# A change to a kernel

A Trainium2 kernel in Tile. Each change is traced through the code before it is run; then its result is given, and at the end why.

## The inputs

From the reference program:

~~~python
D_MODEL = 1024
BATCH = 1
SEQ = 256
DEPTH = 1
ATT_HEADS = 8
HEAD_DIM = 64
ATT_WIDTH = ATT_HEADS * HEAD_DIM
MOBA_BLOCK = 256
MOBA_TOPK = 3
Q_CHUNK = 64
ATT_SCALE = 1.0 / math.sqrt(HEAD_DIM)
SSM_WIDTH = D_MODEL // 2
SSM_GROUP = 16
SSM_GROUPS = SSM_WIDTH // SSM_GROUP
SSM_STATE = 64
DT_MIN = 1e-3
DT_MAX = 1e-1
D_FF = 2816
N_ADA = 9
EPS = 1e-6
NEG = -1e30
IN_SPLITS = [ATT_WIDTH, 2 * ATT_WIDTH, 3 * ATT_WIDTH, 3 * ATT_WIDTH + SSM_WIDTH,
             3 * ATT_WIDTH + SSM_WIDTH + D_MODEL]
IN_COLS = 3 * ATT_WIDTH + SSM_WIDTH + 2 * D_MODEL
kernel_name = "hybrid_moba_s5_macaron_adaln"
_first_inputs = setup_inputs
_narrow_inputs = setup_inputs
~~~

The reference program's inputs, by name, type and shape:

~~~text
x: float32 [1, 256, 1024]
c: float32 [1, 1024]
w_ada: float32 [1, 1024, 9216]
b_ada: float32 [1, 9216]
norm_ffn1: float32 [1, 1024]
w_ffn1_in: float32 [1, 1024, 5632]
w_ffn1_out: float32 [1, 2816, 1024]
norm_mix: float32 [1, 1024]
w_in: float32 [1, 1024, 4096]
lam_re: float32 [1, 32, 64]
lam_im: float32 [1, 32, 64]
log_dt: float32 [1, 32]
ssm_b_re: float32 [1, 32, 64, 16]
ssm_b_im: float32 [1, 32, 64, 16]
ssm_c_re: float32 [1, 32, 16, 64]
ssm_c_im: float32 [1, 32, 16, 64]
ssm_d: float32 [1, 512]
w_glu: float32 [1, 512, 512]
b_glu: float32 [1, 512]
w_br_att: float32 [1, 512, 1024]
w_br_ssm: float32 [1, 512, 1024]
w_out: float32 [1, 1024, 1024]
norm_ffn2: float32 [1, 1024]
w_ffn2_in: float32 [1, 1024, 5632]
w_ffn2_out: float32 [1, 2816, 1024]
norm_final: float32 [1024]
~~~

## The kernel

This version passes the check below. Parts that the changes do not touch are left out, as marked.

~~~python
import math
from collections import deque
from contextlib import ExitStack
import concourse.bass as bass
import concourse.tile as tile
from concourse import mybir
from concourse._compat import with_exitstack
from concourse.masks import make_identity
F32 = mybir.dt.float32
F32R = mybir.dt.float32r
I32 = mybir.dt.int32
AF = mybir.ActivationFunctionType
ALU = mybir.AluOpType
S = 256
D = 1024
FF = 2816
KD = D // 128
NPAIR = FF // 256
HEADS = 8
SCALE = 0.125
EPS = 1e-6
MAGIC = 12582912.0
NC4 = S // 4
NRAW = 4
LATE = 6
NSPLIT = 5
AHEAD = 4
FILL_DELAY = 4
PUMP = 1
MIX_ADA = (0, 0, 1, 1, 1, 1, 1, 1, 1, 1, 1, 1, 1, 1)
HOLD = 3
RAWS = 2
KTILES = 7
WARM = (10, 0, 2, 2, 4)
HOOKS = ((3, 6, 7, 9), (6, 9, 10, 11))
ORDERED = 2
E_ = mybir.EngineType
MAN = None
STREAMED = ("h_hi", "h_lo", "big0", "big1", "ssm_L", "ssm_Pr", "ssm_Pi")
FILL = (
# ... lines 41 to 46 left out
PADW = 32
WN = 128
@with_exitstack
def kernel_body(ctx, tc, T, out):
    nc = tc.nc
    parts = {}
    def part(name):
        parts[name] = ctx.enter_context(tc.tile_pool(name=name, bufs=1))
        return parts[name]
    part("const")
    place = {}
    for i in range(5):
        for t in (STREAMED if i == 0 else ()) + (f"a{i}",):
            place[t] = f"str{i}"
        for t in FILL[i] if i < 4 else ():
            place[t] = f"fill{i}"
    part("str0").tile([128, PAD0 // 4], F32, name="pad0")
# ... lines 64 to 68 left out
    part("wts").tile([128, PADW // 4], F32, name="padw")
    place.update(w_hi="wts", w_lo="wts")
    pool = part("pool")
    class Const:
        def tile(self, shape, dt, name):
            return parts[place.get(name, "const")].tile(shape, dt, name=name)
    const = Const()
    psum = ctx.enter_context(tc.tile_pool(name="psum", bufs=1, space=bass.MemoryType.PSUM))
    def bank(i):
        return psum.tile([128, 512], F32, tag=f"bank{i}", name=f"bank{i}")
    def sb(tag, shape, dt=F32, bufs=1, name=None):
        return parts[place.get(tag, "pool")].tile(shape, dt, tag=tag, name=name or tag, bufs=bufs)
    x, w_ada, w_in = T["x"], T["w_ada"][0], T["w_in"][0]
    NFF = FF // 128
    raw_items = []
    quanta = []
    def add_unit(view, srcs, halves):
        raw_items.append(("w", view, srcs))
        for f in halves:
            quanta.append((len(raw_items) - 1, f))
    def in_unit(w, c0):
        add_unit(
            [KD, 256], [(slice(None), w[:, c0:c0 + 256].rearrange("(k p) c -> p k c", p=128))],
            [lambda r: r[:, :, 0:128], lambda r: r[:, :, 128:256]],
        )
    def two_unit(w, c0, c1):
        add_unit(
            [KD, 256],
            [(slice(128 * i, 128 * i + 128), w[:, c:c + 128].rearrange("(k p) c -> p k c", p=128))
             for i, c in enumerate((c0, c1))],
            [lambda r: r[:, :, 0:128], lambda r: r[:, :, 128:256]],
        )
    def row_unit(w, k0):
        add_unit(
            [2, D], [(slice(None), w[k0 * 128:(k0 + 2) * 128, :].rearrange("(k p) c -> p k c", p=128))],
            [lambda r: r[:, 0:1, :], lambda r: r[:, 1:2, :]],
        )
    def ada_unit(v, j):
        raw_items.append(("a", [2, D], [(
            slice(None),
            w_ada[j * 256:(j + 1) * 256, v * D:(v + 1) * D].rearrange("(k p) c -> p k c", p=128),
        )], v, j))
    def ada_block(b):
        raw_items.append(("b", [KD, 256], [
            (slice(128 * n, 128 * n + 128),
             w_ada[:, v * D + b * 128:v * D + (b + 1) * 128].rearrange("(k p) c -> p k c", p=128))
            for n, v in enumerate((1, 0))
        ]))
    def ffn_plan(first):
        if first:
            pairs = [(first,)] + [(j, j + 1) for j in range(first + 1, NFF, 2)]
            outs = [2, 2, 4] + [2] * (len(pairs) - 3)
        else:
            pairs = [(j, j + 1) for j in range(0, NFF, 2)]
            outs = [0] + [2] * (len(pairs) - 1)
        plan, o = [], 0
        for p, n in zip(pairs, outs):
            plan.append(("in", p))
            for _ in range(min(n, NFF - HOLD - o)):
                plan.append(("out", o))
                o += 1
# ... lines 130 to 133 left out
    def ffn_units(w_gu, w_down, first, spread):
# ... lines 135 to 144 left out
        for kind, a in ffn_plan(first) + [("out", o) for o in range(NFF - HOLD, NFF)]:
            if kind == "in":
                if len(a) == 2:
                    units.append(lambda a=a: in_unit(w_gu, a[0] * 128))
                    units.append(lambda a=a: in_unit(w_gu, FF + a[0] * 128))
                else:
                    units.append(lambda a=a: two_unit(w_gu, a[0] * 128, FF + a[0] * 128))
            elif a % 2 == 0:
                units.append(lambda a=a: row_unit(w_down, a))
        total, put, room = len(spread), 0, len(units) - 5
        for n, u in enumerate(units):
            u()
            while put < total and put * room < total * (n + 1):
                ada_unit(*spread.popleft())
                put += 1
    ffn_units(T["w_ffn1_in"][0], T["w_ffn1_out"][0], KTILES, [(v, j) for v in (2, 4, 3) for j in range(4)])
    mix_ada = deque((v, j) for v in (5, 7, 6) for j in range(4))
    def mix_sprinkle(n=1):
        for _ in range(n):
            if mix_ada:
                ada_unit(*mix_ada.popleft())
    def quarter_units(w, n):
        for j in range(n):
            add_unit(
                [4, 512], [(slice(None), w[:, j * 512:(j + 1) * 512].rearrange("(k p) c -> p k c", p=128))],
                [lambda r: r[:, :, 0:256], lambda r: r[:, :, 256:512]],
            )
    def v_units():
        for j in range(2):
            add_unit(
                [4, 512], [(slice(None), w_in[j * 512:(j + 1) * 512, 1024:1536].rearrange("(k p) c -> p k c", p=128))],
                [lambda r: r[:, 0:2, :], lambda r: r[:, 2:4, :]],
            )
# ... lines 178 to 198 left out
    held = {}
    def load():
        while state["loaded"] < len(raw_items):
# ... lines 202 to 204 left out
            ring = held.setdefault(own, [])
            size = 4 if own else NRAW
            if len(ring) >= size and ring[-size] not in done:
                break
            ring.append(i)
            if own:
                slot, src = item[1] % 4, item[2]
                fc = src.shape[2]
                if slot < 2:
                    r = [sb(f"a{1 + 2 * slot + n}", [128, 1, fc]) for n in range(2)]
                    for n in range(2):
                        nc.sync.dma_start(out=r[n], in_=src[:, n:n + 1, :])
                else:
                    g = sb(f"ssm_G{slot - 2}", [128, 2, fc])
                    nc.sync.dma_start(out=g, in_=src)
                    r = [g[:, n:n + 1, :] for n in range(2)]
            else:
                a, b = item[1]
                r = sb("raw", [128, 2048], bufs=NRAW)[:, 0:a * b].rearrange("p (a b) -> p a b", a=a)
# ... lines 224 to 227 left out
    def consume_ada(i):
# ... lines 229 to 233 left out
        for k in range(2):
            cs = csil[:, 2 * j + k, 0:1]
            if j == 0 and k == 0:
                nc.vector.tensor_scalar(a, r[:, k, :], cs, None, op0=ALU.mult)
            else:
                nc.vector.scalar_tensor_tensor(out=a, in0=r[:, k, :], scalar=cs, in1=a, op0=ALU.mult, op1=ALU.add)
        if j == 3:
            ada_done(v)
    def finish(i):
        done.add(i)
        load()
    def run_ada(i):
        while i < len(raw_items) and raw_items[i][0] == "a" and i not in done:
            consume_ada(i)
            finish(i)
            i += 1
    def split_hi(k):
        i, view = quanta[k]
        r = view(raw_tiles[i])
        a, b = r.shape[1:]
        hi = sb("w_hi", [128, 1024], F32R, bufs=NSPLIT)[:, 0:a * b].rearrange("p (a b) -> p a b", a=a)
        nc.scalar.copy(hi, r)
        state["split"] += 1
        return k, r, hi
    def split_lo(k, r, hi):
        i = quanta[k][0]
        a, b = r.shape[1:]
        lo = sb("w_lo", [128, 1024], F32R, bufs=NSPLIT)[:, 0:a * b].rearrange("p (a b) -> p a b", a=a)
        nc.vector.tensor_tensor(out=lo, in0=r, in1=hi.bitcast(F32), op=ALU.subtract)
        split_tiles[k] = (hi, lo)
        if k + 1 == len(quanta) or quanta[k + 1][0] != i:
            raw_tiles.pop(i)
            finish(i)
            run_ada(i + 1)
    def ensure_split(q):
        while state["split"] <= min(q, len(quanta) - 1) and quanta[state["split"]][0] in raw_tiles:
            split_lo(*split_hi(state["split"]))
    def fill(force=False):
        if pe_fill and (force or pe_fill[0][0] <= state["q"]):
            pe_fill.popleft()[1]()
    def nextq(ahead=AHEAD):
        q = state["q"]
        state["q"] += 1
        ensure_split(q + ahead)
        assert q in split_tiles
        return split_tiles.pop(q)
    def mm3(o, st, mv, first, last):
        nc.tensor.matmul(o, st[0], mv[0], start=first, stop=False)
        nc.tensor.matmul(o, st[0], mv[1], start=False, stop=False)
        nc.tensor.matmul(o, st[1], mv[0], start=False, stop=last)
    rows = [const.tile([n, 128], F32, name=f"rows{i}") for i, n in enumerate((8, 80, 56))]
# ... lines 285 to 291 left out
    def small_loads():
        r0 = 0
        for nm in ("lam_re", "lam_im"):
            nc.gpsimd.dma_start(out=rows[2][r0:r0 + 16, :], in_=T[nm][0].rearrange("(i g) p -> i (g p)", g=2))
            r0 += 16
        for nm, n in (("norm_mix", 8), ("norm_ffn2", 8), ("ssm_d", 4), ("b_glu", 4)):
            nc.gpsimd.dma_start(out=rows[2][r0:r0 + n, :], in_=T[nm].rearrange("o (k p) -> (o k) p", p=128))
            r0 += n
        nc.gpsimd.dma_start(out=ldt2, in_=T["log_dt"].rearrange("o (i g) -> (o g) i", g=2))
    ones = const.tile([128, 128], F32, name="ones")
    nc.vector.memset(ones, 1.0)
    one1 = ones[:, 0:1]
    mhalf = const.tile([128, 2], F32, name="mhalf")
    nc.vector.memset(mhalf, -0.5)
    ident = const.tile([128, 128], F32, name="ident")
    make_identity(nc, ident)
    csil = const.tile([128, KD, 32], F32, name="csil")
    nc.gpsimd.memset(csil, 0.0)
    xT = const.tile([128, KD, S], F32, name="xT")
    ldt2 = const.tile([2, 16], F32, name="ldt2")
    sel = const.tile([2, 2, 64], F32, name="sel")
    cols0 = const.tile([128, 80], F32, name="cols0")
    cols = const.tile([128, 56], F32, name="cols")
    bada = cols0[:, 0:72].rearrange("p (v k) -> p v k", k=KD)
    ldt = const.tile([128, 16], F32, name="ldt")
    norm_cols = {1: cols0[:, 72:80], 4: cols[:, 32:40], 7: cols[:, 40:48]}
    hbglu = const.tile([128, 4], F32, name="hbglu")
    dq = const.tile([128, 16], F32, name="dq")
    lam_r, lam_i = cols[:, 0:16], cols[:, 16:32]
    def small_inputs():
        p = bank(7)
        nc.tensor.transpose(p[:, 0:56], rows[2], ident[0:56, 0:56])
        nc.tensor.matmul(p[:, 64:80], sel.rearrange("k a b -> k (a b)"), ldt2, start=True, stop=True)
        nc.vector.tensor_copy(cols, p[:, 0:56])
        nc.vector.tensor_copy(ldt, p[:, 64:80])
        nc.vector.tensor_scalar(hbglu, cols[:, 52:56], 0.5, None, op0=ALU.mult)
        dv = dq.rearrange("p (j n) -> p j n", n=4)
        for n in range(4):
            nc.scalar.copy(dv[96:128, :, n], cols[32 * n:32 * n + 32, 48:52])
    ada = {v: const.tile([128, KD], F32, name=f"ada{v}") for v in range(9)}
    def ada_cols(v, p, ks):
        o, b, g = ada[v][:, ks], bada[:, v, ks], norm_cols[v][:, ks] if v in norm_cols else None
        if len(p.shape) == 3:
            o, b, g = (z if z is None else z.rearrange("p (q n) -> p q n", n=2) for z in (o, b, g))
        if v in norm_cols:
            nc.vector.scalar_tensor_tensor(out=o, in0=p, scalar=1.0, in1=b, op0=ALU.add, op1=ALU.add)
            nc.vector.tensor_tensor(out=o, in0=o, in1=g, op=ALU.mult)
        else:
            nc.vector.tensor_tensor(out=o, in0=p, in1=b, op=ALU.add)
            if v % 3 == 2:
                nc.vector.tensor_scalar(o, o, 0.5, None, op0=ALU.mult)
    def spacer():
        p = bank(state["bank"])
        nc.tensor.transpose(p[:, 0:8], rows[0], ident[0:8, 0:8])
    def ada_done(v):
        a = acc.pop(v)
        def sums():
            p = bank(state["bank"])
            for q in range(4):
                nc.tensor.matmul(
                    p[32 * q:32 * q + 32, 0:256], ones[:, 0:32], a[:, q * 256:(q + 1) * 256], start=True, stop=True,
                    tile_position=(0, 32 * q),
                )
            rs = sb("ada_rows", [128, 256])
            nc.scalar.copy(rs, p[:, 0:256])
            pe_fill.appendleft((state["q"] + 1, lambda: turn_rows(rs)))
        def turn_rows(rs):
            p = bank(state["bank"])
            for n in range(2):
                nc.tensor.transpose(p[:, n * 128:n * 128 + 128], rs[:, n * 128:(n + 1) * 128], ident)
            ada_cols(v, p[:, 0:256].rearrange("p (n q c) -> p q n c", n=2, q=4)[:, :, :, 0], slice(0, KD))
            pe_fill.append((state["q"] + 2, spacer))
        pe_fill.append((state["q"] + FILL_DELAY, sums))
# ... lines 365 to 378 left out
    def ada_block_cols(b):
        a = block_sb.pop(b)
        p = bank(7)
        for n in range(2):
            nc.tensor.matmul(p[:, n:n + 1], a[:, n * 128:(n + 1) * 128], one1, start=True, stop=True)
        ks = slice(b, b + 1)
        ada_cols(1, p[:, 0:1], ks)
        ada_cols(0, p[:, 1:2], ks)
    def rstd_of(sums):
        r = sb("rstd", [128, 4], bufs=2)
        nc.vector.tensor_scalar(r[:, 0:2], sums, 1.0 / D, EPS, op0=ALU.mult, op1=ALU.add)
        nc.gpsimd.tensor_tensor(out=r[:, 2:4], in0=r[:, 0:2], in1=mhalf, op=ALU.pow)
        return r[:, 2:4]
    def rstd_rows(r, p):
        dg = sb("diag", [128, S])
        nc.vector.tensor_tensor(
            out=dg.rearrange("p (t c) -> p t c", t=2), in0=ident.unsqueeze(1).to_broadcast([128, 2, 128]),
            in1=r.unsqueeze(2).to_broadcast([128, 2, 128]), op=ALU.mult,
        )
        nc.tensor.matmul(p[:, 0:S], ones, dg, start=True, stop=True)
        return p[:, 0:S]
    def new_h():
        return sb("h_hi", [128, KD, S], F32R), sb("h_lo", [128, KD, S], F32R)
    def make_h(h, l, rb, ks):
        A, B = ada[3 * l + 1], ada[3 * l]
        pend = []
        def low():
            k, t = pend.pop(0)
            nc.vector.scalar_tensor_tensor(
                out=h[1][:, k, :], in0=t, scalar=B[:, k:k + 1], in1=h[0][:, k, :].bitcast(F32),
                op0=ALU.add, op1=ALU.subtract,
            )
# ... lines 411 to 421 left out
    def hk(h, k):
        return h[0][:, k, :], h[1][:, k, :]
    def tile_b(o, w, h, nk, c0=0):
        hi, lo = w
        for k in range(nk):
            mm3(o, (hi[:, k, c0:c0 + 128], lo[:, k, c0:c0 + 128]), hk(h, k), k == 0, k == nk - 1)
    def out_banks():
        bs = [bank(4 + j) for j in range(4)]
        return [bs[j // 2][:, (j % 2) * S:(j % 2) * S + S] for j in range(KD)]
    def proj_mm(ob, w, a, j, first, last):
        mm3_o = ob[j]
        wj = (w[0][:, 0, j * 128:(j + 1) * 128], w[1][:, 0, j * 128:(j + 1) * 128])
        nc.tensor.matmul(mm3_o, wj[0], a[0], start=first and j % 2 == 0, stop=False)
        nc.tensor.matmul(mm3_o, wj[0], a[1], start=False, stop=False)
        nc.tensor.matmul(mm3_o, wj[1], a[0], start=False, stop=last and j % 2 == 1)
    def tail_group(g, ob, ws, acts, gate):
        js = (2 * g, 2 * g + 1)
        for n in range(HOLD):
            for j in js:
                proj_mm(ob, ws[n], acts[n], j, False, n == HOLD - 1)
        def add():
            for j in js:
                nc.vector.scalar_tensor_tensor(
                    out=xT[:, j, :], in0=ob[j], scalar=gate[:, j:j + 1], in1=xT[:, j, :], op0=ALU.mult, op1=ALU.add
                )
        return add
    def add_to(o, a):
        nc.vector.tensor_tensor(out=o, in0=o, in1=a, op=ALU.add)
    def square(g, sq):
        nc.scalar.activation(sq, xT[:, 2 * g:2 * g + 2, :], AF.Square)
    def token_sums(p, parts, first=True, last=True):
        for n, z in enumerate(parts):
            for t in range(2):
                nc.tensor.matmul(
                    p[:, t:t + 1], z[:, t * 128:(t + 1) * 128], one1, start=(first and n == 0 and t == 0),
                    stop=(last and n == len(parts) - 1 and t == 1),
                )
        return p[:, 0:2]
    def proj_tail(ob, ws, acts, gate, each):
        sq = sb("h_lo", [128, KD // 2, 2, S])
        for g in range(KD // 2):
            tail_group(g, ob, ws, acts, gate)()
            each(g)
            square(g, sq[:, g])
            if g == 2:
                add_to(sq[:, 0], sq[:, 1])
                add_to(sq[:, 0], sq[:, 2])
        add_to(sq[:, 0], sq[:, 3])
        return lambda: [sq[:, 0, n, :] for n in range(2)]
    def final_tail(ob, ws, acts, gate, each):
        total, sq = sb("silu", [128, 2, S]), sb("act_f", [128, 2, S])
        for g in range(2):
            tail_group(g, ob, ws, acts, gate)()
            square(g, sq if g else total)
            each(g)
        add_to(total, sq)
        with tc.manual_schedule():
            p = bank(2)
            for g in range(2, 4):
                add = tail_group(g, ob, ws, acts, gate)
                if g == 3:
                    token_sums(p, [total[:, n, :] for n in range(2)], True, False)
                add()
                sq = sb(f"a{g}", [128, 2, S])
# ... lines 486 to 489 left out
                if g == 2:
                    last = sq
            r = rstd_of(token_sums(p, [sq[:, n, :] for n in range(2)], False, True))
            each(2)
            each(3)
        return r
    XW = S + 2
    def raw_rows(l, first_tag):
        A, B = ada[3 * l + 1], ada[3 * l]
# ... lines 499 to 506 left out
        def each(g):
            for n in range(2):
                j = 2 * g + n
                hi, lo = xg[g][:, n, 0, 0:S], xg[g][:, n, 1, 0:S]
                nc.scalar.activation(hi, xT[:, j, :], AF.Copy, scale=A[:, j:j + 1])
                stt(lo, xT[:, j, :], A[:, j:j + 1], hi.bitcast(F32), ALU.mult, ALU.subtract)
        return xg, each
    def raw_pair(xg, bs, ahead=AHEAD, mid=None, late=None):
        w = [nextq(ahead)]
        if mid:
            mid()
        w.append(nextq(ahead))
        for k in range(KD):
            if late and k == LATE:
                late()
            for (hi, lo), b in zip(w, bs):
                x_hi, x_lo = xg[k // 2][:, k % 2, 0], xg[k // 2][:, k % 2, 1]
                mm3(b[:, 0:XW], (hi[:, k, :], lo[:, k, :]), (x_hi, x_lo), k == 0, k == KD - 1)
    turn = ExitStack()
    def act_tile(g):
        return sb(f"a{g % 5}", [128, 2, 2, S], F32R)
    def ffn_evac(dst, pg, pu, f):
        hi, lo = dst[:, :, 0, :], dst[:, :, 1, :]
        nc.scalar.activation(f, pg, AF.Silu)
        nc.vector.tensor_tensor(out=f, in0=f, in1=pu, op=ALU.mult)
        nc.scalar.copy(hi, f)
        nc.vector.tensor_tensor(out=lo, in0=f, in1=hi.bitcast(F32), op=ALU.subtract)
    def evac_tile(g):
        return sb(("silu", "act_f")[g % 2], [128, 2, S])
    def ffn(h, gate, first, step, each, prepare=None, raw=None, final=False):
        acts = {}
        ng = 0 if first else 4
        raws = 0 if first else 2 * RAWS
        if first:
            pb = [bank(b) for b in range(first)]
            for kb in range(KD):
                order = ExitStack()
                if kb < ORDERED:
                    order.enter_context(tc.manual_schedule(engines=MAN))
                w = [nextq(1), nextq(0)]
                for n in range(2):
                    his, los = (z[:, 0] for z in w[n])
                    passes = ((his, 0), (his, 1), (los, 0))
                    for m in range(first * 3):
                        b, y = (m % first, m // first) if kb < ORDERED else divmod(m, 3)
                        if m % 3 == 0:
                            i = n * first + m // 3
# ... lines 554 to 558 left out
                        nc.tensor.matmul(
                            pb[b][:, n * S:(n + 1) * S], z[:, b * 128:(b + 1) * 128], h[hl][:, kb, :],
                            start=(kb == 0 and n == 0 and y == 0), stop=(kb == KD - 1 and n == 1 and y == 2),
                        )
                order.close()
            for b in range(first):
                if b % 2 == 0:
                    at, ev = act_tile(ng), evac_tile(ng)
                    ng += 1
                d = at[:, b % 2:b % 2 + 1]
                p3 = pb[b].rearrange("p (a b) -> p a b", a=2)
                ffn_evac(d, p3[:, 0:1, :], p3[:, 1:2, :], ev[:, b % 2:b % 2 + 1, :])
                acts[b] = (d[:, 0, 0, :], d[:, 0, 1, :])
        ob = None
        for kind, a in ffn_plan(first):
            if kind == "in":
                if a[0] < raws:
                    at = act_tile(ng)
                    ng += 1
                    raw(a[0] // 2, at)
                    for i, j in enumerate(a):
                        acts[j] = (at[:, i, 0, :], at[:, i, 1, :])
                    continue
                pg, pu = bank(0), bank(1)
                for p in (pg, pu):
                    for n in range(len(a)):
                        tile_b(p[:, n * S:(n + 1) * S], nextq(), h, KD)
                        step()
                at = act_tile(ng)
                ng += 1
                n = len(a)
                g3, u3 = (p.rearrange("p (a b) -> p a b", a=2)[:, 0:n, :] for p in (pg, pu))
                ffn_evac(at[:, 0:n], g3, u3, evac_tile(ng)[:, 0:n, :])
                for i, j in enumerate(a):
                    acts[j] = (at[:, i, 0, :], at[:, i, 1, :])
            else:
                if ob is None:
                    ob = out_banks()
# ... lines 597 to 600 left out
        while pe_fill:
            fill(True)
        ws = [nextq(ahead=NSPLIT - 1 - i) for i in range(HOLD)]
        each = each()
        if not final:
            turn.enter_context(tc.manual_schedule())
        return (final_tail if final else proj_tail)(
            ob, ws, [acts[NFF - HOLD + i] for i in range(HOLD)], gate, each
        )
    P16 = [128, 16]
    ssm = {}
    prep_ok = [True]
    def small(name, shape=P16):
        return const.tile(list(shape), F32, name=name)
    scr_n = iter(range(1000))
    def tt(o, a, b, op):
        nc.vector.tensor_tensor(out=o, in0=a, in1=b, op=op)
    def stt(o, a, s, b, op0, op1):
        nc.vector.scalar_tensor_tensor(out=o, in0=a, scalar=s, in1=b, op0=op0, op1=op1)
    def ts1(o, a, s0, op0, s1=None, op1=None):
        if op1 is None:
            nc.vector.tensor_scalar(o, a, s0, None, op0=op0)
        else:
            nc.vector.tensor_scalar(o, a, s0, s1, op0=op0, op1=op1)
    def scratch(n):
        return [const.tile(P16, F32, name=f"scr{next(scr_n)}") for _ in range(n)]
    def exp_exact(o, a):
        t, k, r, p = scratch(4)
        ts1(r, a, 88.0, ALU.min, -87.0, ALU.max)
        yield
        ts1(t, r, 1.0 / math.log(2.0), ALU.mult, MAGIC, ALU.add)
# ... lines 632 to 649 left out
    PI_A = 3.140625
    PI_B = 0.0009670257568359375
    PI_C = 6.277114152908325e-07
# ... lines 653 to 684 left out
    def together(*gens):
        gens = list(gens)
        while gens:
            for g in list(gens):
                if next(g, gens) is gens:
                    gens.remove(g)
                else:
                    yield
    def cmul(o_r, o_i, a_r, a_i, b_r, b_i, tmp):
        tt(o_r, a_r, b_r, ALU.mult)
        tt(tmp, a_i, b_i, ALU.mult)
        yield
        tt(o_i, a_r, b_i, ALU.mult)
        tt(o_r, o_r, tmp, ALU.subtract)
        yield
        tt(tmp, a_i, b_r, ALU.mult)
        tt(o_i, o_i, tmp, ALU.add)
        yield
    def csq(o_r, o_i, a_r, a_i):
        t, = scratch(1)
        tt(t, a_i, a_i, ALU.mult)
        stt(o_i, a_r, 2.0, a_i, ALU.mult, ALU.mult)
        tt(o_r, a_r, a_r, ALU.mult)
        tt(o_r, o_r, t, ALU.subtract)
    b_buf = sb("kT", [128, 3, 16, 16])
    b_raw, ptmp = [b_buf[:, 0], b_buf[:, 1]], b_buf[:, 2]
    pc_buf = sb("qT", [128, 4, 16, 16])
    pcs = [[pc_buf[:, 2 * i], pc_buf[:, 2 * i + 1]] for i in range(2)]
    c_raw = [sb(n, [128, 4, 2, 64]) for n in ("ssm_Pr", "ssm_Pi")]
    def ssm_loads():
        for i, nm in enumerate(("ssm_b_re", "ssm_b_im")):
            nc.sync.dma_start(out=b_raw[i], in_=T[nm][0].rearrange("(i g) p c -> (g p) i c", g=2))
        for i, nm in enumerate(("ssm_c_re", "ssm_c_im")):
            nc.sync.dma_start(out=c_raw[i][:, :, 0, :], in_=T[nm][0].rearrange("(j g) c p -> (g c) j p", g=8))
            nc.gpsimd.tensor_copy(c_raw[i][:, :, 1, :], c_raw[i][:, :, 0, :])
    def bc(a, n):
        return a.unsqueeze(2).to_broadcast([128, 16, n])
    Gp = [sb(f"big{i}", [128, 16, 4, 2, 16]) for i in range(2)]
    def ssm_prep():
# ... lines 724 to 755 left out
        R = sb("ssm_R", [128, 16, NC4])
        yield
        yield
        nc.scalar.copy(R, bc(mag, NC4))
        nc.gpsimd.memset(R[:, :, 0:1], 0.0)
        ssm["R"] = R
        yield
        pw = pcs
        def place(dst, tau, srcs):
            for d, s in zip(dst, srcs):
                for g in range(2):
                    nc.scalar.copy(d[64 * g:64 * g + 64, :, tau, g, :], s[64 * g:64 * g + 64])
# ... lines 768 to 782 left out
        for i in range(2):
# ... lines 784 to 789 left out
            for g in range(2):
                rs = slice(64 * g, 64 * g + 64)
                for d in (Cc[i][rs], Cm[i][rs, :, g, :]):
                    nc.scalar.activation(d, pv[rs, :, g, :], AF.Copy, scale=-1.0 if i else 1.0)
            yield
        G = [sb(f"ssm_G{i}", [128, 16, 128]) for i in range(2)]
        for i in range(2):
            for q in range(4):
# ... lines 798 to 806 left out
                yield
        ssm["G"] = G
        p = bank(2)
        for j in range(4):
# ... lines 811 to 826 left out
        L = ssm_L
        pq = p.rearrange("p (i c) -> p i c", c=32)
        k0 = sb("ssm_U", [128, 16, 32])
        hi = slice(96, 128)
        tt(k0[hi], ident[hi, 96:128].unsqueeze(1).to_broadcast([32, 16, 32]),
           dq[hi].unsqueeze(2).to_broadcast([32, 16, 32]), ALU.mult)
        tt(k0[hi], k0[hi], pq[hi], ALU.add)
        for t0 in range(4):
            rs = slice(32 * t0, 32 * t0 + 32)
            for t1 in range(t0, 4):
                s = 3 - (t1 - t0)
                src = k0[hi] if s == 3 else pq[32 * s:32 * s + 32]
                nc.scalar.copy(L[rs, :, t1, :], src)
        ssm["L"] = L
        yield
        H = [sb(f"big{i}", [128, 16, 4, 2, 16]) for i in range(2)]
# ... lines 843 to 847 left out
        for n in range(4):
# ... lines 849 to 862 left out
            yield
        ssm["H"] = H
        E = [(si, co)]
        e_r, e_i = co, si
        for n in range(2):
            n_r, n_i = small(f"e{n}r"), small(f"e{n}i")
            csq(n_r, n_i, e_r, e_i)
            e_r, e_i = n_r, n_i
        Pr = sb("ssm_Pr", [128, 16, NC4])
        Pi = sb("ssm_Pi", [128, 16, NC4])
        tm = Cm[0].rearrange("p i g c -> p i (g c)")
        nc.gpsimd.memset(Pr[:, :, 0:1], 1.0)
        nc.gpsimd.memset(Pi[:, :, 0:1], 0.0)
        yield
        k = 1
        while k < NC4:
            yield from cmul(Pr[:, :, k:2 * k], Pi[:, :, k:2 * k], Pr[:, :, 0:k], Pi[:, :, 0:k],
                 bc(e_r, k), bc(e_i, k), tm[:, :, 0:k])
            k *= 2
            if k < NC4:
                n_r, n_i = small(f"e{k}kr"), small(f"e{k}ki")
                csq(n_r, n_i, e_r, e_i)
                e_r, e_i = n_r, n_i
            yield
        ssm["P"] = (Pr, Pi)
    dist = const.tile([128, S], F32, name="dist")
    def attn_consts():
        di = sb("h_t", [128, S], I32, bufs=3)
        nc.gpsimd.iota(di, pattern=[[-1, S]], base=128, channel_multiplier=1)
        nc.vector.tensor_copy(dist, di)
        nc.gpsimd.affine_select(
            out=dist, in_=dist, compare_op=ALU.is_ge, fill=1.0e32, base=128,
            pattern=[[-1, S]], channel_multiplier=1,
        )
    def prepare(kb, i):
        at = HOOKS[kb == 1]
        if i == at[0]:
            ada_block_mm(kb)
        if i == at[1]:
            ada_block_cols(kb)
            make_h(h, 0, rb0, (kb,))
        if i == at[2]:
            ensure_split(2 * kb)
        if i == at[3]:
            ensure_split(2 * kb + 1)
        if i > 2 and kb > 1:
            pump(1, True)
    start = ExitStack()
    start.enter_context(tc.manual_schedule())
    warm_p = bank(6)
    def warm(n):
        for _ in range(n):
            nc.tensor.matmul(warm_p[:, 0:WN], ones, ones[:, 0:1].to_broadcast([128, WN]), start=True, stop=True)
    warm(WARM[0])
    nc.scalar.activation(const.tile([128, 1], F32, name="act0"), one1, AF.Silu)
# ... lines 918 to 920 left out
    ss = const.tile([128, 2], F32, name="ss0")
    xb = [bank(j) for j in range(4)]
    def x_copy(j, engine):
        engine(xT[:, 2 * j:2 * j + 2, :].rearrange("p a b -> p (a b)"), xb[j])
    for t in range(2):
        nc.scalar.activation(sb("ssm_L", [128, D]), xn[t], AF.Square, accum_out=ss[:, t:t + 1])
        for k in range(KD):
            c0 = (k % 2) * S + t * 128
            nc.tensor.transpose(xb[k // 2][:, c0:c0 + 128], xn[t][:, k * 128:(k + 1) * 128], ident)
        warm(WARM[1 + t])
    x_copy(0, nc.vector.tensor_copy)
    r0 = rstd_of(ss)
    for j in range(1, 4):
        x_copy(j, nc.scalar.copy)
    colp = bank(7)
    nc.tensor.transpose(colp[:, 0:80], rows[1], ident[0:80, 0:80])
    nc.vector.tensor_copy(cols0, colp[:, 0:80])
    ada_block_mm(0)
    warm(WARM[3])
    rbp = rstd_rows(r0, bank(4))
    rb0 = sb("at_bias", [128, S])
    nc.vector.tensor_copy(rb0, rbp)
    h = new_h()
    w0 = split_hi(0)
    ada_block_cols(0)
    warm(WARM[4])
    make_h(h, 0, rb0, (0,))
    split_lo(*w0)
    ensure_split(1)
    small_loads()
    nc.gpsimd.memset(sel, 1.0)
    nc.gpsimd.affine_select(
        out=sel, in_=sel, compare_op=ALU.is_equal, fill=0.0, base=0, pattern=[[-1, 2], [0, 64]], channel_multiplier=1
    )
    Cm = [sb(f"v{i}", [128, 16, 2, 16]) for i in range(2)]
    ssm_L = sb("ssm_L", [128, 16, 4, 32])
    for g in Gp + Cm + [ssm_L]:
        nc.gpsimd.memset(g, 0.0)
    start.close()
    prep = ssm_prep()
    def step1():
        fill()
        pump(PUMP)
    def pump(n, early=False):
        for _ in range(n):
            if prep_ok[0] or not early:
                next(prep, None)
    xg = []
    def raw_start(l, first_tag):
        g, f = raw_rows(l, first_tag)
        xg[:] = g
        return f
    def scaled(o, p, rb, bias, c):
        nc.vector.tensor_tensor(out=o, in0=p[:, 0:S], in1=rb, op=ALU.mult)
        nc.vector.tensor_copy(bias[:, c:c + 1], p[:, S:S + 1])
    def norm_pair(total, b, bs):
        rb, p = sb("at_bias", [128, S]), bank(b)
        r = rstd_of(token_sums(p, total()))
        dg = sb("diag", [128, S])
        def mid():
            nc.vector.tensor_tensor(
                out=dg.rearrange("p (t c) -> p t c", t=2), in0=ident.unsqueeze(1).to_broadcast([128, 2, 128]),
                in1=r.unsqueeze(2).to_broadcast([128, 2, 128]), op=ALU.mult,
            )
        def late():
            nc.tensor.matmul(p[:, 256:512], ones, dg, start=True, stop=True)
            nc.scalar.copy(rb, p[:, 256:512])
        raw_pair(xg, bs, 2, mid, late)
        turn.close()
        return rb
    total = ffn(h, ada[2], KTILES, step1, lambda: raw_start(1, 2), prepare=prepare)
    qT = sb("qT", [128, 4, S])
    qb = sb("rawb", [128, 8])
    pairs = [[bank(0), bank(1)], [bank(4), bank(5)], [bank(6), bank(7)]]
    raw_pair(xg, pairs[0], 2)
    rb = norm_pair(total, 2, pairs[1])
    for _ in prep:
        pass
    kT = sb("kT", [128, 4, S])
    attn_consts()
    def raw_evac(n):
        for c in range(2):
            j = 2 * n + c
            t = sb("act_f", [128, 2, S])[:, c, :]
            scaled(t, pairs[n][c], rb, qb, j)
            nc.scalar.activation((qT, kT)[j // 4][:, j % 4, :], t, AF.Identity, bias=qb[:, j:j + 1])
    raw_evac(0)
    raw_pair(xg, pairs[2])
    raw_evac(1)
    pairs.append([bank(0), bank(1)])
    raw_pair(xg, pairs[3])
    raw_evac(2)
    raw_evac(3)
    h = new_h()
    make_h(h, 1, rb, range(KD))
    vb = [bank(2), bank(3)]
    vt = [sb(f"v{t}", [128, 512]) for t in range(2)]
    for q in range(4):
        w = nextq()
        for kk in range(2):
            k = 2 * q + kk
            for t in range(2):
                ts = slice(t * 128, (t + 1) * 128)
                mm3(vb[t], (h[0][:, k, ts], h[1][:, k, ts]), (w[0][:, kk, :], w[1][:, kk, :]), k == 0, k == KD - 1)
    for t in range(2):
        nc.scalar.copy(vt[t], vb[t])
    pe_fill.appendleft((0, spacer))
    U = sb("ssm_U", [128, 16, NC4 + 1])
    nc.gpsimd.memset(U[:, :, 0:1], 0.0)
    for j in range(4):
        p = bank(4 + j)[:, 0:S]
        tile_b(p, nextq(), h, KD)
        fill()
        pv = p.rearrange("p (c t) -> p t c", t=4)
        for n in range(4):
            for t in range(4):
                o = U[32 * t:32 * t + 32, 4 * j + n, 1:NC4 + 1]
                i_ = pv[32 * n:32 * n + 32, t, :]
                if t < 2:
                    nc.scalar.copy(o, i_)
                else:
                    nc.vector.tensor_copy(o, i_)
    S_b = {}
    def s_mm(f):
        S_b[f] = (bank(2), bank(3))
        for i in range(8):
            for n in range(2):
                nc.tensor.matmul(
                    S_b[f][n][:, i * 64:(i + 1) * 64], ssm["G"][n][:, 8 * f + i, :],
                    U[:, 8 * f + i, 0:NC4], start=True, stop=True,
                )
    Xs = {}
    scan_b = []
    def scan(f):
        Pr, Pi = (t[:, 8 * f:8 * f + 8, :] for t in ssm["P"])
        Rf = ssm["R"][:, 8 * f:8 * f + 8, :].rearrange("p a b -> p (a b)")
        sr, si = (b.rearrange("p (a b) -> p a b", a=8) for b in S_b[f])
        shp = [128, 8, NC4]
        ac = sb(f"a{f}", [128, 2] + shp[1:])
        a, c = ac[:, 0], ac[:, 1]
        if f == 0:
            scan_b.append(sb("a3", [128, 2] + shp[1:]))
        b = scan_b[0][:, f]
        flat = lambda z: z.rearrange("p a b -> p (a b)")
        tt(a, Pr, sr, ALU.mult)
        tt(b, Pi, si, ALU.mult)
        tt(a, a, b, ALU.add)
        tt(c, Pr, si, ALU.mult)
        tt(b, Pi, sr, ALU.mult)
        tt(c, c, b, ALU.subtract)
        yield
        z = sb("a2", [128, 2] + shp[1:])
        zr, zi = z[:, 0], z[:, 1]
        nc.vector.tensor_tensor_scan(out=flat(zr), data0=Rf, data1=flat(a), initial=0.0, op0=ALU.mult, op1=ALU.add)
        nc.vector.tensor_tensor_scan(out=flat(zi), data0=Rf, data1=flat(c), initial=0.0, op0=ALU.mult, op1=ALU.add)
        xr, xi = a, c
        tt(xr, Pr, zr, ALU.mult)
        yield
        tt(b, Pi, zi, ALU.mult)
        tt(xr, xr, b, ALU.subtract)
        tt(xi, Pr, zi, ALU.mult)
        tt(b, Pi, zr, ALU.mult)
        tt(xi, xi, b, ALU.add)
        Xs[f] = (xr, xi)
        yield
    Y_b = {}
    def y_mm(f, m):
        if m == 0:
            Y_b[f] = bank(2 + f)
        jj, t = divmod(m, 4)
        o = Y_b[f][:, jj * S + t * NC4:jj * S + (t + 1) * NC4]
        for y in range(3):
            for n in range(4):
                i = 4 * jj + n
                ii = 8 * f + i
                if y < 2:
                    st, mv = ssm["H"][y][:, ii, t].rearrange("p g c -> p (g c)"), Xs[f][y][:, i, :]
                else:
                    st, mv = ssm["L"][:, ii, t, :], U[:, ii, 1:NC4 + 1]
                nc.tensor.matmul(
                    o[32 * n:32 * n + 32], st, mv, start=(y == 0), stop=(y == 2), tile_position=(0, 32 * n)
                )
    yg = {}
    def gelu(f):
        if f == 0:
            yt = sb("a2", [128, 4, S])
            yg.update({j: yt[:, j, :] for j in range(4)})
        for j in range(2):
            nc.scalar.activation(
                yg[2 * f + j].rearrange("p (c t) -> p t c", t=4),
                Y_b[f][:, j * S:(j + 1) * S].rearrange("p (t c) -> p t c", t=4), AF.Gelu_apprx_tanh,
            )
    at_s = []
    sc_b = {}
    pn = {}
    ya = []
    pv_b = {}
    def qk_mm(hd):
        j, o = hd // 2, 64 * (hd % 2)
        p = bank(0)
        sc_b[hd] = p
        nc.tensor.matmul(p[:, 0:128], qT[o:o + 64, j, 0:128], kT[o:o + 64, j, 0:128], start=True, stop=True)
        nc.tensor.matmul(p[:, 128:384], qT[o:o + 64, j, 128:256], kT[o:o + 64, j, :], start=True, stop=True)
    def softmax(hd):
        p = sc_b.pop(hd)
        bt = sb("at_bias", [128, S])
        nc.scalar.mul(bt, dist, -(2.0 ** -(hd + 1)) / SCALE)
        if not at_s:
            at_s.append(sb("a4", [128, 2, 512]))
        s = at_s[0][:, hd % 2, 0:384]
        st = sb("at_st", [128, 8], bufs=2)
        e = sb("at_e", [128, 384], bufs=2)
        regs = [(slice(0, 128), slice(128, 256)), (slice(128, 384), slice(0, 256))]
        for n, (r, b) in enumerate(regs):
            nc.vector.tensor_tensor_reduce(
                out=s[:, r], in0=bt[:, b], in1=p[:, r], scale=1.0, scalar=-3.0e38,
                op0=ALU.add, op1=ALU.max, accum_out=st[:, n:n + 1],
            )
        nc.vector.tensor_scalar(st[:, 2:4], st[:, 0:2], -SCALE, None, op0=ALU.mult)
        for n, (r, b) in enumerate(regs):
            nc.scalar.activation(
                e[:, r], s[:, r], AF.Exp, bias=st[:, 2 + n:3 + n], scale=SCALE, accum_out=st[:, 4 + n:5 + n]
            )
        nc.vector.reciprocal(st[:, 6:8], st[:, 4:6])
        for n, (r, b) in enumerate(regs):
            nc.vector.tensor_scalar(e[:, r], e[:, r], st[:, 6 + n:7 + n], None, op0=ALU.mult)
        pn[hd] = e
    pts = {}
    def p_t(hd):
        e = pn.pop(hd)
        p = bank(1)
        for n in range(3):
            nc.tensor.transpose(p[:, n * 128:(n + 1) * 128], e[:, n * 128:(n + 1) * 128], ident)
        t = sb(("silu", "act_f")[hd % 2], [128, 384])
        nc.scalar.copy(t[:, 0:256], p[:, 0:256])
        nc.scalar.copy(t[:, 256:384], p[:, 256:384])
        pts[hd] = t
    def pv_mm(hd):
        if hd % 2 == 0:
            return
        j = hd // 2
        p = bank(7)
        pv_b[j] = p
        if not ya:
            ya.extend(sb(n, [128, 4, S], F32R) for n in ("ssm_Pr", "ssm_Pi"))
        for n in range(2):
            for i in (hd - 1, hd):
                o = 64 * (i % 2)
                cs = slice(i * 64, i * 64 + 64)
                if n == 0:
                    nc.tensor.matmul(p[o:o + 64, 0:256], vt[0][:, cs], pts[i][:, 0:256], start=True, stop=False)
                else:
                    nc.tensor.matmul(p[o:o + 64, 128:256], vt[1][:, cs], pts.pop(i)[:, 256:384], start=False, stop=True)
        if hd % 2 == 1:
            pp = pv_b.pop(j)[:, 0:S]
            nc.scalar.copy(ya[0][:, j, :], pp)
            nc.vector.tensor_tensor(out=ya[1][:, j, :], in0=pp, in1=ya[0][:, j, :].bitcast(F32), op=ALU.subtract)
    s_mm(0)
    sg = [scan(0), scan(1)]
    gt = [sb(f"ssm_G{i}", [128, KD, S]) for i in range(2)]
    events = {}
    state["bank"] = 1
    def at(n, f, *a):
        events.setdefault(n, []).append((f, a))
    for hd in range(8):
        n = 2 * hd - (hd > 6)
        at(n, qk_mm, hd)
        at(n, softmax, hd)
        at(n + 1, p_t, hd)
        at(n + 2, pv_mm, hd)
    for n in range(3):
        at(n, lambda: next(sg[0], None))
        at(n + 2, lambda: next(sg[1], None))
    at(1, s_mm, 1)
    narrow = deque((f, m) for f in range(2) for m in range(8))
    at(12, gelu, 0)
    at(13, gelu, 1)
    for n in range(16):
        g, j = divmod(n, 8)
        p = bank(4 + n % 3)[:, 0:S]
        hi, lo = nextq()
        for k in range(KD):
            mm3(p, (hi[:, k, :], lo[:, k, :]), hk(h, k), k == 0, k == KD - 1)
            if n > 5 and k % 3 == 1 and narrow:
                y_mm(*narrow.popleft())
        nc.scalar.activation(gt[g][:, j, :], p, AF.Tanh, scale=0.5)
        for f, a in events.get(n, []):
            f(*a)
        fill()
    yy = (sb("h_hi", [128, KD, S], F32R), sb("h_lo", [128, KD, S], F32R))
    yh = [y[:, 0:4, :] for y in yy]
    ys = [y[:, 4:8, :] for y in yy]
    for j in range(4):
        nc.scalar.copy(yh[0][:, j, :], yg[j])
        nc.vector.tensor_tensor(out=yh[1][:, j, :], in0=yg[j], in1=yh[0][:, j, :].bitcast(F32), op=ALU.subtract)
    def glu():
        for q in range(2):
            p = bank(2 + q)
            w = nextq()
            tgs = sb(f"a{q}", [128, 2, S])
            for c in range(2):
                tile_b(p[:, c * S:(c + 1) * S], w, yh, 4, c * 128)
            for c in range(2):
                j = 2 * q + c
                pp = p[:, c * S:(c + 1) * S]
                tg = tgs[:, c, :]
                nc.scalar.activation(tg, pp, AF.Tanh, bias=hbglu[:, j:j + 1], scale=0.5)
                stt(tg, tg, 1.0, yg[j], ALU.add, ALU.mult)
                nc.scalar.activation(ys[0][:, j, :], tg, AF.Copy, scale=0.5)
                stt(ys[1][:, j, :], tg, 0.5, ys[0][:, j, :].bitcast(F32), ALU.mult, ALU.subtract)
    glu()
    m1 = sb("big0", [128, KD, S])
    for q in range(4):
        p = bank(4 + q)
        w = nextq()
        for c in range(2):
            tile_b(p[:, c * S:(c + 1) * S], w, ya, 4, c * 128)
        fill()
        p3 = p.rearrange("p (a b) -> p a b", a=2)
        stt(m1[:, 2 * q:2 * q + 2, :], gt[0][:, 2 * q:2 * q + 2, :], 1.0, p3, ALU.add, ALU.mult)
    mg = (sb("big1", [128, KD, S], F32R), sb("ssm_L", [128, KD, S], F32R))
    for q in range(4):
        p = bank(4 + q)
        w = nextq()
        for c in range(2):
            tile_b(p[:, c * S:(c + 1) * S], w, ys, 4, c * 128)
        fill()
        p3 = p.rearrange("p (a b) -> p a b", a=2)
        js = slice(2 * q, 2 * q + 2)
        mt = sb(f"a{3 + q % 2}", [128, 2, S])
        stt(mt, gt[1][:, js, :], 1.0, p3, ALU.add, ALU.mult)
        tt(m1[:, js, :], m1[:, js, :], mt, ALU.add)
        nc.scalar.copy(mg[0][:, js, :], m1[:, js, :])
        tt(mg[1][:, js, :], m1[:, js, :], mg[0][:, js, :].bitcast(F32), ALU.subtract)
    state["bank"] = 3
    ob = out_banks()
    for k in range(KD - HOLD):
        w = nextq()
        for j in range(KD):
            proj_mm(ob, w, (mg[0][:, k, :], mg[1][:, k, :]), j, k == 0, False)
        fill()
    while pe_fill:
        fill(True)
    ws = [nextq(ahead=NSPLIT - 1 - i) for i in range(HOLD)]
    ks = range(KD - HOLD, KD)
    each = raw_start(2, 0)
    turn.enter_context(tc.manual_schedule())
    total = proj_tail(ob, ws, [(mg[0][:, k, :], mg[1][:, k, :]) for k in ks], ada[5], each)
    fb = {}
    nc.sync.dma_start(out=rows[0], in_=T["norm_final"].rearrange("(k p) -> k p", p=128))
    nf = const.tile([128, KD], F32, name="nf")
    def final_gain():
        p = bank(3)
        nc.tensor.transpose(p[:, 0:KD], rows[0], ident[0:8, 0:8])
        nc.vector.tensor_copy(nf, p[:, 0:KD])
    pe_fill.append((state["q"] + 8, final_gain))
    def each(g):
        if g == 0:
            for t in range(2):
                for c in range(2):
                    fb[t, c] = bank((0, 1, 4, 5)[2 * t + c])
        for j in (2 * g, 2 * g + 1):
            z = sb("h_t", [128, S], bufs=3)
            nc.scalar.activation(z, xT[:, j, :], AF.Copy, scale=nf[:, j:j + 1])
            for t in range(2):
                nc.tensor.transpose(
                    fb[t, j // 4][:, (j % 4) * 128:(j % 4 + 1) * 128], z[:, t * 128:(t + 1) * 128], ident
                )
    h = new_h()
    rb = []
    def raw2(i, act):
        bg, bu = [bank(0), bank(1)], [bank(2), bank(3)]
        b = sb("rawc", [128, 4], bufs=2)
        raw_pair(xg, bg, 2 if i == 0 else AHEAD)
        if i == 0:
            rb.append(norm_pair(total, 6, bu))
        s, f = evac_tile(0), evac_tile(1)
        for c in range(2):
            scaled(s[:, c, :], bg[c], rb[0], b, c)
            nc.scalar.activation(s[:, c, :], s[:, c, :], AF.Silu, bias=b[:, c:c + 1])
        if i:
            raw_pair(xg, bu)
        for c in range(2):
            scaled(f[:, c, :], bu[c], rb[0], b, 2 + c)
            stt(f[:, c, :], f[:, c, :], b[:, 2 + c:3 + c], s[:, c, :], ALU.add, ALU.mult)
        hi, lo = act[:, :, 0, :], act[:, :, 1, :]
        nc.scalar.copy(hi, f)
        nc.vector.tensor_tensor(out=lo, in0=f, in1=hi.bitcast(F32), op=ALU.subtract)
        if i == RAWS - 1:
            make_h(h, 2, rb[0], range(KD))
    r = ffn(h, ada[8], 0, fill, lambda: each, raw=raw2, final=True)
    for t in range(2):
        o = sb(("ssm_Pr", "ssm_Pi")[t], [128, D])
        for c in range(2):
            cs = slice(c * 512, (c + 1) * 512)
            if t:
                nc.scalar.activation(o[:, cs], fb[t, c], AF.Copy, scale=r[:, t:t + 1])
            else:
                nc.vector.tensor_scalar(o[:, cs], fb[t, c], r[:, t:t + 1], None, op0=ALU.mult)
            nc.sync.dma_start(out=out[0, t * 128:(t + 1) * 128, cs], in_=o[:, cs])
_INS = ["x", "c", "w_ada", "b_ada", "norm_ffn1", "w_ffn1_in", "w_ffn1_out", "norm_mix", "w_in",
# ... lines 1322 to 1324 left out
_OUTS = [((1, 256, 1024), "float32")]
def kernel(**inputs):
# ... lines 1327 to 1333 left out
    for name in _INS:
        a = _np.ascontiguousarray(inputs[name])
        arrays[f"in_{name}_dram"] = a
        args[name] = nc.dram_tensor(f"in_{name}_dram", a.shape, _mybir.dt.from_np(a.dtype), kind="ExternalInput").ap()
    outs = []
    for i, (shape, dtype) in enumerate(_OUTS):
        dt = _mybir.dt.from_np(_np.dtype(dtype))
        outs.append(nc.dram_tensor(f"out_{i}_dram", shape, dt, kind="ExternalOutput").ap())
# ... lines 1342 to 1346 left out
~~~

## The check

Each version is built for the chip and then run in the instruction-level simulator with its race detector on. The run must end, and the outputs must be finite and agree with the reference within bounds. A version can fail by a data race, a semaphore race, a deadlock, NaN or inf, wrong values, a read of memory that it has not written, or a refusal by the build. The simulator fills memory that was never written with NaN and refuses most reads of bytes that still belong to an earlier tile. Tile gives a tile its slot at its first write; tiles of one tag take their slots in the order in which the code first writes them, while other ready work may be reordered; a deadlock over slots is found when the kernel is built. The race detector takes semaphore waits and drains, with what follows from them, as order. Queue order serves between TensorE's matmuls and transposes, except in the row-tile case below; on another engine it does not order a compute instruction's write after an earlier compute instruction's read, whatever the distance. It also counts as data races, when nothing orders them, two engines on one PSUM bank and 32-partition quadrant, reads included; two matmuls from different row tiles of one tiling mode into one bank and quadrant; and two Pool instructions in which different Q7 cores both read or both write the same 16 partitions, the cores being counted from each operand's start partition. A wait on an engine's compute instruction covers its earlier compute instructions. Most reads of SBUF or PSUM bytes last written under another tensor's name are refused, padding included.

## Change 1, to the kernel above

~~~diff
--- before.py
+++ after.py
@@ -1024,7 +1024,18 @@
                 mm3(vb[t], (h[0][:, k, ts], h[1][:, k, ts]), (w[0][:, kk, :], w[1][:, kk, :]), k == 0, k == KD - 1)
     for t in range(2):
         nc.scalar.copy(vt[t], vb[t])
+    S_b = {}
+    def s_mm(f):
+        S_b[f] = (bank(2), bank(3))
+        for i in range(8):
+            for n in range(2):
+                nc.tensor.matmul(
+                    S_b[f][n][:, i * 64:(i + 1) * 64], ssm["G"][n][:, 8 * f + i, :],
+                    U[:, 8 * f + i, 0:NC4], start=True, stop=True,
+                )
     pe_fill.appendleft((0, spacer))
+    gates = ExitStack()
+    gates.enter_context(tc.manual_schedule(engines={E_.PE}))
     U = sb("ssm_U", [128, 16, NC4 + 1])
     nc.gpsimd.memset(U[:, :, 0:1], 0.0)
     for j in range(4):
@@ -1040,15 +1051,8 @@
                     nc.scalar.copy(o, i_)
                 else:
                     nc.vector.tensor_copy(o, i_)
-    S_b = {}
-    def s_mm(f):
-        S_b[f] = (bank(2), bank(3))
-        for i in range(8):
-            for n in range(2):
-                nc.tensor.matmul(
-                    S_b[f][n][:, i * 64:(i + 1) * 64], ssm["G"][n][:, 8 * f + i, :],
-                    U[:, 8 * f + i, 0:NC4], start=True, stop=True,
-                )
+        if j == 2:
+            s_mm(0)
     Xs = {}
     scan_b = []
     def scan(f):
@@ -1115,12 +1119,15 @@
     pn = {}
     ya = []
     pv_b = {}
-    def qk_mm(hd):
-        j, o = hd // 2, 64 * (hd % 2)
-        p = bank(0)
-        sc_b[hd] = p
-        nc.tensor.matmul(p[:, 0:128], qT[o:o + 64, j, 0:128], kT[o:o + 64, j, 0:128], start=True, stop=True)
-        nc.tensor.matmul(p[:, 128:384], qT[o:o + 64, j, 128:256], kT[o:o + 64, j, :], start=True, stop=True)
+    def qk_mm(j):
+        for i in range(2):
+            sc_b[2 * j + i] = bank(6 * i)
+        for c, r in ((slice(0, 128), slice(0, 128)), (slice(128, 384), slice(128, 256))):
+            for i in range(2):
+                o = 64 * i
+                nc.tensor.matmul(
+                    sc_b[2 * j + i][:, c], qT[o:o + 64, j, r], kT[o:o + 64, j, 0:r.stop], start=True, stop=True
+                )
     def softmax(hd):
         p = sc_b.pop(hd)
         bt = sb("at_bias", [128, S])
@@ -1148,7 +1155,7 @@
     pts = {}
     def p_t(hd):
         e = pn.pop(hd)
-        p = bank(1)
+        p = bank((1, 7)[hd % 2])
         for n in range(3):
             nc.tensor.transpose(p[:, n * 128:(n + 1) * 128], e[:, n * 128:(n + 1) * 128], ident)
         t = sb(("silu", "act_f")[hd % 2], [128, 384])
@@ -1175,38 +1182,40 @@
             pp = pv_b.pop(j)[:, 0:S]
             nc.scalar.copy(ya[0][:, j, :], pp)
             nc.vector.tensor_tensor(out=ya[1][:, j, :], in0=pp, in1=ya[0][:, j, :].bitcast(F32), op=ALU.subtract)
-    s_mm(0)
     sg = [scan(0), scan(1)]
     gt = [sb(f"ssm_G{i}", [128, KD, S]) for i in range(2)]
     events = {}
     state["bank"] = 1
     def at(n, f, *a):
         events.setdefault(n, []).append((f, a))
-    for hd in range(8):
-        n = 2 * hd - (hd > 6)
-        at(n, qk_mm, hd)
-        at(n, softmax, hd)
-        at(n + 1, p_t, hd)
-        at(n + 2, pv_mm, hd)
+    at(2, s_mm, 1)
     for n in range(3):
         at(n, lambda: next(sg[0], None))
         at(n + 2, lambda: next(sg[1], None))
-    at(1, s_mm, 1)
+    for j in range(4):
+        for i in range(2):
+            at(3 * j + 5, p_t, 2 * j + i)
+            at(min(3 * j + 7, 15), pv_mm, 2 * j + i)
+    for j in range(4):
+        at(3 * j + 2, qk_mm, j)
+        for i in range(2):
+            at(3 * j + 2, softmax, 2 * j + i)
     narrow = deque((f, m) for f in range(2) for m in range(8))
-    at(12, gelu, 0)
-    at(13, gelu, 1)
+    at(11, gelu, 0)
+    at(14, gelu, 1)
     for n in range(16):
         g, j = divmod(n, 8)
-        p = bank(4 + n % 3)[:, 0:S]
+        p = bank((4, 5, 7, 1)[n] if n < 4 else 4 + n % 2)[:, 0:S]
         hi, lo = nextq()
         for k in range(KD):
             mm3(p, (hi[:, k, :], lo[:, k, :]), hk(h, k), k == 0, k == KD - 1)
-            if n > 5 and k % 3 == 1 and narrow:
+            if n > 7 and k % 3 == 1 and narrow:
                 y_mm(*narrow.popleft())
         nc.scalar.activation(gt[g][:, j, :], p, AF.Tanh, scale=0.5)
         for f, a in events.get(n, []):
             f(*a)
         fill()
+    gates.close()
     yy = (sb("h_hi", [128, KD, S], F32R), sb("h_lo", [128, KD, S], F32R))
     yh = [y[:, 0:4, :] for y in yy]
     ys = [y[:, 4:8, :] for y in yy]
~~~

### Trace

1. Hunks in order.
 - `S_b` and `s_mm` move above the U loop; `gates` opens `tc.manual_schedule(engines={E_.PE})`.
 - `s_mm(0)` moves from after the U loop to `if j == 2`. It touches banks 2 and 3, `ssm_G0/1` and U.
 - `qk_mm` takes a pair index j and uses bank 0 for the even head, bank 6 for the odd one.
 - `p_t` uses bank 1 or 7.
 - Events: `s_mm(1)` at n=2, softmaxes in pairs at 2, 5, 8, 11, `p_t` at 5, 8, 11, 14, `pv_mm` at 7, 10, 13, 15, gelu at 11 and 14.
 - Main banks are 4, 5, 7, 1, then 4 + n%2. `y_mm` starts at n=8. `gates.close()` follows the loop.

2. Names. `s_mm` reads U as a closure variable, and U is assigned before the call at j=2. `ssm["G"]` is set by the time `for _ in prep: pass` ends, well before. `manual_schedule` already takes an `engines` keyword in `engines=MAN`. `E_` is `mybir.EngineType`; the Trainium skill lists PE as TensorE's internal name. `turn` was closed inside `norm_pair`, so the new scope does not nest in it, and `gates.close()` precedes the next `turn.enter_context`.

3. Does `s_mm(0)` at j=2 read unwritten U? With f=0 it reads `U[:, i, 0:NC4]` for i = 0..7. Column 0 comes from the memset. Columns 1..63 of row 4j+n come from trip j, so rows 0..3 are written at j=0 and rows 4..7 at j=1. All 128 partitions are covered by t = 0..3. `s_mm(1)` reads rows 8..15, written at j=2 and 3, and runs at n=2. All reads follow their writes.

4. Banks 2 and 3 at j=2. The earlier tiles include `vb`, last read by `nc.scalar.copy(vt[t], vb[t])`, before. The fills of the U loop use `bank(state["bank"])`, whose initial value is in left-out lines. Suppose it is 3, and a fill at j=3 opens a new bank 3 tile while `S_b[0]` still waits to be read at n=0. PE, now in code order, would wait there for scan(0)'s first part. That part runs on VectorE, which is outside the manual set, and needs only `s_mm(0)` (earlier on PE), Pr, Pi and the tiles a0 and a3, whose older readers precede. No instruction behind the blocked PE one is needed, so the wait ends.

5. `gt` against `ssm["G"]`. `gt[0]` has tag `ssm_G0` and is first written by the Tanh at n=0, while `s_mm(1)` reads `ssm["G"][0]` at n=2. With PE in order this is the dangerous spot: the Tanh waits for `s_mm(1)`, so `s_mm(1)` must not wait for the Tanh. PE before it: n=0 in bank 4, n=1 in bank 5, n=2 in bank 7, plus fills in bank 1. None of these reuses a bank held by a blocked Tanh. Bank 7 was last U's j=3 and is evacuated. `s_mm(1)` itself needs banks 2 and 3, whose `S_b[0]` tiles scan(0)'s first part at n=0 reads last. The first reuse of bank 4 is at n=4, after `s_mm(1)`. n=3 takes bank 1, behind the fills. No cycle. ScalarE is not in the manual set, so its split copies can pass the blocked Tanh.

6. Could splits starve PE meanwhile? At n=0, 1, 2 the `w_hi`/`w_lo` slots are released by matmuls on PE, which run ahead of any Tanh. Nothing there depends on `gt`.

7. Ada sums with PE in order. `sums` reads the accumulator and is emitted after FILL_DELAY = 4 quanta, and the V loop has no `fill()`. Might VectorE block on the next accumulator until `sums` runs? `consume_ada` is partly left out, so its buffer count is unseen. Splits run 4 quanta ahead and `raw` has 4 slots, so a blocked ada unit leaves PE several quanta of work before it reaches the fill. The printed lines show no cycle.

8. Scans. events[2] is `s_mm(1)`, sg[1], sg[0], then qk and softmax. The first part of scan(1) reads `S_b[1]`, set just before. Its `a2` tile opens at n=3, after scan(0)'s third part at n=2 read the old one. sg[1] ends at n=4, giving `Xs[1]`.

9. `qk_mm`. The first slices are c=0:128, r=0:128 with kT 0:128; the second are c=128:384, r=128:256 with kT 0:256, so 256 columns each side. These are the same products as before. Do row tiles 0 and 64 meet in one bank? i=0 always writes bank 0 and i=1 always bank 6, both as fp32 within 2 KiB. The Trainium skill's PSUM page forbids different row tiles of one mode in one bank and quadrant; here the banks differ. Both products have start=True on disjoint columns and neither accumulates, so clearing bits costs nothing.

10. Banks 0 and 6 over time. Bank 0's prior tile is `pairs[3]`, read by `raw_evac(3)`. Bank 6's is U's j=2. The main loop now uses 4, 5, 7 and 1 only, so it does not touch 6. Softmaxes 2j and 2j+1 follow at the same n and pop their own tile; the next qk is three trips on.

11. Ring tiles. `at_e` has bufs=2. softmax(0) and (1) fill both at n=2; events[5] lists p_t(0), p_t(1) before softmax(2), because the p_t events are registered first. The same holds at 8 and 11. `at_st` is local to a softmax. `at_s` keeps one half per parity, and its half is rewritten only after the Exp read, which Tile tracks.

12. `silu`/`act_f`: p_t at 5 writes both, `pv_mm(1)` at 7 reads both, and the next p_t is at 8. The last pair is 14 then min(16, 15) = 15. Head order is kept, and the odd call does the pair work.

13. Bank 7: main n=2, p_t(odd) at 5, 8, 11, 14, pv at 7, 10, 13, 15. Each tile is written and read whole before the next in code order. Bank 1: fills, main n=3, p_t(even). The same applies.

14. `ya` takes `ssm_Pr/Pi` at n=7; Pr and Pi are last read at n=4. The m1 and mg tiles come later.

15. `y_mm`: k = 1, 4, 7 gives three per trip from n=8: 3, 6, 9, 12, 15, and the sixteenth at n=13. f=0's eight end at n=10 and gelu(0) is at 11; f=1 ends at 13 and gelu(1) is at 14. `Y_b[0]` is bank 2 and `Y_b[1]` bank 3, free since scan(1) at n=2. The gelu tile `a2` follows scan(1)'s z, read at n=4. All 16 are consumed.

16. Weighing. No printed line gives an unwritten read, a changed product or a closed cycle. The riskiest new access is `s_mm(1)` at n=2 under in-order PE against the Tanh into `gt[0]`. It is closed by `(4, 5, 7, 1)[n] if n < 4`, which keeps the first four gate tiles off any bank waiting on that Tanh. What remains is a small deadlock risk through the unseen ada buffering. The forecast is that the version passes.

Verdict before the run: it passes the check (chance of passing: 80 in 100).

### Result

The version passed the check. It also gave the right result on a Trainium2 chip.

## Why change 1 passed

A near version deadlocked:

~~~text
DeadlockException: Deadlock detected!
Tile ssm_G0_3694 (needed by I-3756, InstActivation from kernel.py::1218) is waiting for a slot of tag 'ssm_G0' (without tag= or offset=, a tile's tag is its name) of pool 'pool' (bufs=1); all of that tag's slots are held by ssm_G0_1428.
Tile bank4_3810 (needed by I-3815, InstMatmult from kernel.py::281) is waiting for a slot of tag 'bank4' (without tag= or offset=, a tile's tag is its name) of pool 'psum' (bufs=1); all of that tag's slots are held by bank4_3727.
[cut]
~~~

From that version to this one (the hunks that bear on the fault; 6 others are left out):

~~~diff
--- before.py
+++ after.py
@@ -1210,5 +1206,5 @@
     for n in range(16):
         g, j = divmod(n, 8)
-        p = bank(4 + n % 2)[:, 0:S]
+        p = bank((4, 5, 7, 1)[n] if n < 4 else 4 + n % 2)[:, 0:S]
         hi, lo = nextq()
         for k in range(KD):
~~~

The place that could break is the Tanh of gate 0. It writes `gt[0]`, whose tag `ssm_G0` has one slot, held by `ssm["G"][0]` until `s_mm(1)` has read it. `s_mm(1)` is called in the events of n=2, after that trip's gate matmuls, and `gates` keeps TensorE in code order. So the gate matmuls of n=0, 1 and 2 must all get a bank without any Tanh having run.

`p = bank((4, 5, 7, 1)[n] if n < 4 else 4 + n % 2)` gives them banks 4, 5 and 7. Bank 4 returns at n=4, after `s_mm(1)`, which in turn needs only banks 2 and 3, whose `S_b[0]` tiles scan(0)'s first part at n=0 reads last.

The near version had `p = bank(4 + n % 2)`, so n=2 asked for bank 4 again. Its message shows the two waits: an activation waiting for `ssm_G0`, held by `ssm_G0_1428`, and a matmul at `mm3` waiting for `bank4`, held by `bank4_3727`. That is likely gate 0's Tanh and gate 2's first matmul. The missing link follows from the code: the release of `ssm_G0` needs `s_mm(1)`, queued behind that matmul. The rule comes from the code and the message: in an order held fixed on TensorE, no matmul ahead of the slot's last reader may need a bank freed only by the slot's waiter.

The trace in hindsight. The forecast was right. Step 5 decided it: it named the Tanh into `gt[0]` against `s_mm(1)`, listed banks 4, 5 and 7 for n=0, 1, 2, and put the first reuse of bank 4 at n=4; the near version's message confirms that cycle. Step 4 supposed the fill bank of the U loop, since its initial value is left out, and step 7 rested on the partly left-out `consume_ada`. The pass settles both doubts as far as a build deadlock goes. It also agrees with step 9, where the two row tiles of `qk_mm` write banks 0 and 6.

To carry over. When a change fixes TensorE's order around a late reader of a one-slot tag, list the banks of each matmul before that reader and check that none is reused while its evacuation waits for the same slot.
